# SBUF layout of the whole trunk: tile families regrouped into separate pools, with spacer pools and a padded constant tile

A Trainium2 kernel in Tile, reviewed for correctness before it was run.

## The reference

~~~python
import jax, jax.numpy as jnp
from jax import lax
import numpy as np
D_MODEL = 1024
BATCH = 1
SEQ = 256
DEPTH = 2
HEAD_DIM = 64
N_HEADS = D_MODEL // HEAD_DIM
N_SB_HEADS = N_HEADS // 2
N_MOBA_HEADS = N_HEADS - N_SB_HEADS
N_FOX_HEADS = N_HEADS
Q_BLOCK = 128
MOBA_BLOCK = 256
MOBA_TOPK = 3
ROPE_THETA = 10000.0
MEM_LEN = 256
XA_HEADS = 4
XA_HEAD_DIM = 64
XA_DIM = XA_HEADS * XA_HEAD_DIM
D_FF = 2816
CONV_WIDTH = 3
RMS_EPS = 1e-6
NEG_INF = -1e9
N_EVEN = (DEPTH + 1) // 2
N_ODD = DEPTH // 2
kernel_name = "hybrid_stickbreak_moba_fox_convffn"
def rmsnorm(x, g):
    xf = x.astype(jnp.float32)
    y = xf * lax.rsqrt(jnp.mean(xf * xf, axis=-1, keepdims=True) + RMS_EPS)
    return (y * g.astype(jnp.float32)).astype(x.dtype)
def rope(x, positions):
    half = HEAD_DIM // 2
    inv_freq = ROPE_THETA ** (-jnp.arange(half, dtype=jnp.float32) / half)
    ang = positions.astype(jnp.float32)[:, None, :, None] * inv_freq
    cos, sin = jnp.cos(ang), jnp.sin(ang)
    xf = x.astype(jnp.float32)
    x1, x2 = xf[..., :half], xf[..., half:]
    return jnp.concatenate([x1 * cos - x2 * sin, x2 * cos + x1 * sin], axis=-1).astype(x.dtype)
def to_chunks(a):
    B, H, S = a.shape[:3]
    a = a.reshape((B, H, S // Q_BLOCK, Q_BLOCK) + a.shape[3:])
    return jnp.moveaxis(a, 2, 0)
def from_chunks(o):
    n, B, H, qb, dh = o.shape
    return jnp.moveaxis(o, 0, 2).reshape(B, H, n * qb, dh)
def stick_breaking_attention(q, k, v):
    S, dh = q.shape[2], q.shape[3]
    scale = dh ** -0.5
    key_pos = jnp.arange(S)
    def block(args):
        qb, start = args
        z = jnp.einsum('bhtd,bhsd->bhts', qb, k).astype(jnp.float32) * scale
        qpos = start + jnp.arange(Q_BLOCK)
        past = key_pos[None, :] < qpos[:, None]
        log_beta = jax.nn.log_sigmoid(z)
        log_1mb = jnp.where(past, log_beta - z, 0.0)
        tail = lax.cumsum(log_1mb, axis=3, reverse=True) - log_1mb
        a = jnp.where(past, jnp.exp(log_beta + tail), 0.0)
        return jnp.einsum('bhts,bhsd->bhtd', a.astype(v.dtype), v)
    starts = jnp.arange(S // Q_BLOCK) * Q_BLOCK
    return from_chunks(lax.map(block, (to_chunks(q), starts)))
def moba_attention(q, k, v):
    B, H, S, dh = q.shape
    scale = dh ** -0.5
    nb = -(-S // MOBA_BLOCK)
    pad = nb * MOBA_BLOCK - S
    kb = jnp.pad(k, ((0, 0), (0, 0), (0, pad), (0, 0))).reshape(B, H, nb, MOBA_BLOCK, dh)
    vb = jnp.pad(v, ((0, 0), (0, 0), (0, pad), (0, 0))).reshape(B, H, nb, MOBA_BLOCK, dh)
    k_mean = jnp.mean(kb.astype(jnp.float32), axis=3)
    n_sel = min(MOBA_TOPK, nb)
    bi = jnp.arange(B)[:, None, None, None]
    hi = jnp.arange(H)[None, :, None, None]
    blk_ids = jnp.arange(nb)
    def block(args):
        qb, start = args
        own = start // MOBA_BLOCK
        qpos = start + jnp.arange(Q_BLOCK)
        gate = jnp.einsum('bhtd,bhnd->bhtn', qb.astype(jnp.float32), k_mean)
        gate = jnp.where(blk_ids < own, gate, NEG_INF)
        _, idx = lax.top_k(gate, n_sel)
        valid = jnp.arange(n_sel) < own
        kg = kb[bi, hi, idx]
        vg = vb[bi, hi, idx]
        s_sel = jnp.einsum('bhtd,bhtnkd->bhtnk', qb, kg).astype(jnp.float32) * scale
        s_sel = jnp.where(valid[:, None], s_sel, NEG_INF).reshape(B, H, Q_BLOCK, n_sel * MOBA_BLOCK)
        k_own = lax.dynamic_index_in_dim(kb, own, axis=2, keepdims=False)
        v_own = lax.dynamic_index_in_dim(vb, own, axis=2, keepdims=False)
        s_own = jnp.einsum('bhtd,bhkd->bhtk', qb, k_own).astype(jnp.float32) * scale
        own_pos = own * MOBA_BLOCK + jnp.arange(MOBA_BLOCK)
        s_own = jnp.where(own_pos[None, :] <= qpos[:, None], s_own, NEG_INF)
        p = jax.nn.softmax(jnp.concatenate([s_sel, s_own], axis=-1), axis=-1).astype(v.dtype)
        p_sel = p[..., :n_sel * MOBA_BLOCK].reshape(B, H, Q_BLOCK, n_sel, MOBA_BLOCK)
        p_own = p[..., n_sel * MOBA_BLOCK:]
        return (jnp.einsum('bhtnk,bhtnkd->bhtd', p_sel, vg)
                + jnp.einsum('bhtk,bhkd->bhtd', p_own, v_own))
    starts = jnp.arange(S // Q_BLOCK) * Q_BLOCK
    return from_chunks(lax.map(block, (to_chunks(q), starts)))
def forgetting_attention(q, k, v, log_f):
    S, dh = q.shape[2], q.shape[3]
    scale = dh ** -0.5
    key_pos = jnp.arange(S)
    c = lax.cumsum(log_f, axis=2)
    def block(args):
        qb, cb, start = args
        qpos = start + jnp.arange(Q_BLOCK)
        s = (jnp.einsum('bhtd,bhsd->bhts', qb, k).astype(jnp.float32) * scale
             + cb[..., None] - c[:, :, None, :])
        s = jnp.where(key_pos[None, :] <= qpos[:, None], s, NEG_INF)
        p = jax.nn.softmax(s, axis=-1).astype(v.dtype)
        return jnp.einsum('bhts,bhsd->bhtd', p, v)
    starts = jnp.arange(S // Q_BLOCK) * Q_BLOCK
    return from_chunks(lax.map(block, (to_chunks(q), to_chunks(c), starts)))
def split_heads(a, n_heads):
    B, S, _ = a.shape
    return a.reshape(B, S, n_heads, HEAD_DIM).transpose(0, 2, 1, 3)
def merge_heads(o):
    B, H, S, dh = o.shape
    return o.transpose(0, 2, 1, 3).reshape(B, S, H * dh)
def sb_moba_mixer(h, positions, w_in, w_out):
    qkv = h @ w_in
    q = split_heads(qkv[..., :D_MODEL], N_HEADS)
    k = split_heads(qkv[..., D_MODEL:2 * D_MODEL], N_HEADS)
    v = split_heads(qkv[..., 2 * D_MODEL:], N_HEADS)
    o_sb = stick_breaking_attention(q[:, :N_SB_HEADS], k[:, :N_SB_HEADS], v[:, :N_SB_HEADS])
    o_moba = moba_attention(rope(q[:, N_SB_HEADS:], positions),
                            rope(k[:, N_SB_HEADS:], positions), v[:, N_SB_HEADS:])
    return merge_heads(jnp.concatenate([o_sb, o_moba], axis=1)) @ w_out
def fox_mixer(h, w_in, b_f, w_out):
    proj = h @ w_in
    q = split_heads(proj[..., :D_MODEL], N_FOX_HEADS)
    k = split_heads(proj[..., D_MODEL:2 * D_MODEL], N_FOX_HEADS)
    v = split_heads(proj[..., 2 * D_MODEL:3 * D_MODEL], N_FOX_HEADS)
    f_logit = (proj[..., 3 * D_MODEL:] + b_f).astype(jnp.float32)
    log_f = jax.nn.log_sigmoid(f_logit).transpose(0, 2, 1)
    return merge_heads(forgetting_attention(q, k, v, log_f)) @ w_out
def memory_cross_attention(h, mem_h, w_q, w_kv, w_out):
    B, S, _ = h.shape
    M = mem_h.shape[1]
    q = (h @ w_q).reshape(B, S, XA_HEADS, XA_HEAD_DIM)
    kv = (mem_h @ w_kv).reshape(B, M, 2, XA_HEADS, XA_HEAD_DIM)
    k, v = kv[:, :, 0], kv[:, :, 1]
    s = jnp.einsum('bshd,bmhd->bhsm', q, k).astype(jnp.float32) * (XA_HEAD_DIM ** -0.5)
    p = jax.nn.softmax(s, axis=-1).astype(h.dtype)
    o = jnp.einsum('bhsm,bmhd->bshd', p, v).reshape(B, S, XA_DIM)
    return o @ w_out
def conv_ffn(h, w_up, conv_w, conv_b, w_down):
    S = h.shape[1]
    u = h @ w_up
    up = jnp.pad(u, ((0, 0), (CONV_WIDTH - 1, 0), (0, 0)))
    c = conv_b
    for i in range(CONV_WIDTH):
        c = c + up[:, i:i + S] * conv_w[i]
    gate, val = c[..., :D_FF], c[..., D_FF:]
    return (jax.nn.silu(gate) * val) @ w_down
def setup_inputs(seed: int = 0) -> dict:
    key = jax.random.key(seed)
    ks = jax.random.split(key, 24)
    nrm = lambda k, shape, s: jax.random.normal(k, shape, jnp.float32) * s
    D = D_MODEL
    positions = jnp.broadcast_to(jnp.arange(SEQ, dtype=jnp.int32)[None, :], (BATCH, SEQ))
    fox_b_f = (jnp.broadcast_to(jnp.linspace(1.0, 4.0, N_FOX_HEADS, dtype=jnp.float32), (N_ODD, N_FOX_HEADS))
               + nrm(ks[9], (N_ODD, N_FOX_HEADS), 0.1))
    return {
        "x": nrm(ks[0], (BATCH, SEQ, D), 1.0),
        "mem": nrm(ks[1], (BATCH, MEM_LEN, D), 1.0),
        "positions": positions,
        "norm_mix_g": 1.0 + nrm(ks[2], (DEPTH, D), 0.02),
        "norm_xa_g": 1.0 + nrm(ks[3], (DEPTH, D), 0.02),
        "norm_mem_g": 1.0 + nrm(ks[4], (DEPTH, D), 0.02),
        "norm_ffn_g": 1.0 + nrm(ks[5], (DEPTH, D), 0.02),
        "ab_w_in": nrm(ks[6], (N_EVEN, D, 3 * D), D ** -0.5),
        "ab_w_out": nrm(ks[7], (N_EVEN, D, D), D ** -0.5),
        "fox_w_in": nrm(ks[8], (N_ODD, D, 3 * D + N_FOX_HEADS), D ** -0.5),
        "fox_b_f": fox_b_f,
        "fox_w_out": nrm(ks[10], (N_ODD, D, D), D ** -0.5),
        "xa_w_q": nrm(ks[11], (DEPTH, D, XA_DIM), D ** -0.5),
        "xa_w_kv": nrm(ks[12], (DEPTH, D, 2 * XA_DIM), D ** -0.5),
        "xa_w_out": nrm(ks[13], (DEPTH, XA_DIM, D), XA_DIM ** -0.5),
        "ffn_w_up": nrm(ks[14], (DEPTH, D, 2 * D_FF), D ** -0.5),
        "ffn_conv_w": nrm(ks[15], (DEPTH, CONV_WIDTH, 2 * D_FF), CONV_WIDTH ** -0.5),
        "ffn_conv_b": nrm(ks[16], (DEPTH, 2 * D_FF), 0.02),
        "ffn_w_down": nrm(ks[17], (DEPTH, D_FF, D), D_FF ** -0.5),
        "final_norm_g": 1.0 + nrm(ks[18], (D,), 0.02),
    }
def reference(x, mem, positions, norm_mix_g, norm_xa_g, norm_mem_g, norm_ffn_g,
              ab_w_in, ab_w_out, fox_w_in, fox_b_f, fox_w_out,
              xa_w_q, xa_w_kv, xa_w_out, ffn_w_up, ffn_conv_w, ffn_conv_b, ffn_w_down,
              final_norm_g):
    h = x
    for layer in range(DEPTH):
        n = layer // 2
        hn = rmsnorm(h, norm_mix_g[layer])
        if layer % 2 == 0:
            h = h + sb_moba_mixer(hn, positions, ab_w_in[n], ab_w_out[n])
        else:
            h = h + fox_mixer(hn, fox_w_in[n], fox_b_f[n], fox_w_out[n])
        h = h + memory_cross_attention(rmsnorm(h, norm_xa_g[layer]), rmsnorm(mem, norm_mem_g[layer]),
                                       xa_w_q[layer], xa_w_kv[layer], xa_w_out[layer])
        h = h + conv_ffn(rmsnorm(h, norm_ffn_g[layer]), ffn_w_up[layer], ffn_conv_w[layer],
                         ffn_conv_b[layer], ffn_w_down[layer])
    return rmsnorm(h, final_norm_g)
_drawn_inputs = setup_inputs
def setup_inputs(seed=0):
    import zlib
    import numpy as np
    out = dict(_drawn_inputs(seed))
    spreads = {}
    factors = {'norm_mix_g': 3.379,
     'norm_xa_g': 8.0,
     'norm_mem_g': 8.0,
     'norm_ffn_g': 2.732,
     'ffn_conv_b': 2.902,
     'final_norm_g': 2.9}
    for name, (base, spread) in spreads.items():
        noise = np.random.default_rng([zlib.crc32(name.encode()), seed]).standard_normal(out[name].shape)
        drawn = base * np.exp(spread * noise) if base else spread * noise
        out[name] = __import__('jax').numpy.asarray(drawn.astype(out[name].dtype))
    for name, factor in factors.items():
        out[name] = (out[name] * factor).astype(out[name].dtype)
    return out
~~~

## The kernel before

This version passed the check below.

~~~python
from contextlib import ExitStack
import numpy as np
import concourse.bass as bass
import concourse.tile as tile
from concourse import mybir
from concourse._compat import with_exitstack
F32 = mybir.dt.float32
F32R = mybir.dt.float32r
BF16 = mybir.dt.bfloat16
I32 = mybir.dt.int32
AF = mybir.ActivationFunctionType
ALU = mybir.AluOpType
AX = mybir.AxisListType
P = 128
T = 256
D = 1024
KD = D // P
DH = 64
DFF = 2816
KF = DFF // P
BLK = 1024
WARM = 9
RAW = 4
LATER = -200
LATE = ((2, 3), (2, 2), (2, 2))
EPS = 1e-6
SCALE = DH ** -0.5
MASKED = -1e30
G_MIX, G_XA, G_MEM, G_FFN, G_FIN = 0, 16, 32, 48, 64
C_CONV = 72
C_BF = C_CONV + 2 * 4 * 2 * KF
C_FREQ = C_BF + 1
N_SMALL = C_FREQ + 1
K_ID, K_ONE, K_TRI, K_NONE, K_ROT, K_MASK = 0, 128, 256, 384, 512, 640
N_CONST = 640 + 128 + 384
DOWN = ((0, 8), (8, 15), (15, 22))
TWO_PI = 6.283185307179586
MAGIC = 12582912.0
def _pieces():
    rest, out = TWO_PI, []
    for bits in (8, 8, 8, 24):
        e = int(np.floor(np.log2(rest)))
        q = 2.0 ** (e - bits + 1)
        c = float(np.floor(rest / q) * q)
        out.append(c)
        rest -= c
    return out
class Block:
    def __init__(self, hi, lo):
        self.hi = hi
        self.lo = lo
@with_exitstack
def trunk(ctx: ExitStack, tc: tile.TileContext, a: dict, out: bass.AP):
    nc = tc.nc
    pool = lambda name, bufs=1, **kw: ctx.enter_context(tc.tile_pool(name=name, bufs=bufs, **kw))
    cst = pool("cst")
    wraw = pool("wraw", 7)
    wsp = pool("wsp", 5)
    act = pool("act", 1)
    tmp = pool("tmp", 2)
    psA = pool("psA", 2, space=bass.MemoryType.PSUM)
    psS = pool("psS", 4, space=bass.MemoryType.PSUM)
    psO = pool("psO", 1, space=bass.MemoryType.PSUM)
    psM = pool("psM", 1, space=bass.MemoryType.PSUM)
    NX, NG, NP = 8, 16, 12
    def bank(pl, tag, width=512):
        return pl.tile([P, 512], F32, tag=tag, name=tag)[:, :width]
    def accA():
        return bank(psA, "acc", T)
    def accS():
        return bank(psS, "sc", T)
    def order(later, earlier):
        tc.add_manual_dep(later.ins, earlier.ins.name,
                          mybir.DependencyInfo(mybir.DependencyClass.NoSync, mybir.DependencyReason.DATA),
                          reason="order")
    fences = []
    def fence(skip, on_act, on_dve):
        fences.append([skip, on_act, on_dve])
    def block(src, cols=BLK, pieces=2):
        raw = wraw.tile([P, BLK], F32, tag="raw", name="raw")
        hi = wsp.tile([P, BLK], F32R, tag="whi", name="whi")
        lo = wsp.tile([P, BLK], F32R, tag="wlo", name="wlo")
        nc.sync.dma_start(raw[:, :cols], src)
        step = cols // pieces
        for c in range(0, cols, step):
            s = slice(c, c + step)
            i = nc.scalar.activation(hi[:, s], raw[:, s], AF.Copy)
            j = nc.vector.tensor_sub(lo[:, s], raw[:, s], hi[:, s].bitcast(F32))
            for skip, on_act, on_dve in fences:
                if -4 < skip <= 0:
                    order(i, on_act)
                    order(j, on_dve)
        for f in fences:
            f[0] -= 1
        return Block(hi, lo)
    h2 = [act.tile([P, 2 * T], F32, tag=f"h{k}", name=f"h{k}") for k in range(KD // 2)]
    h = [h2[k // 2][:, (k % 2) * T:(k % 2 + 1) * T] for k in range(KD)]
    small = cst.tile([P, N_SMALL], F32, name="small")
    const = cst.tile([P, N_CONST], F32, name="const")
    raw0 = wraw.tile([P, BLK], F32, tag="raw", name="raw")
    nc.sync.dma_start(small[:, :C_CONV], a["small"][:, :C_CONV])
    for k in range(KD // 2):
        s = slice(k * 2 * P, (k + 1) * 2 * P)
        nc.sync.dma_start(raw0[:, s], a["ab_in"][0][:, s])
        nc.sync.dma_start(h2[k], a["x"][:, k * 2 * T:(k + 1) * 2 * T])
    ident = const[:, K_ID:K_ID + P]
    signs = cst.tile([P, 2 * P], F32R, name="signs")
    tri, negones = signs[:, :P], signs[:, P:]
    ones = const[:, K_ONE:K_ONE + P]
    rot = const[:, K_ROT:K_ROT + P]
    half = cst.tile([P, 2], F32, name="half")
    nc.gpsimd.memset(half, -0.5)
    cmask = const[:, K_MASK + P:K_MASK + P + 384]
    masks = cst.tile([P, 2 * P], BF16, name="masks")
    identb, strict = masks[:, :P], masks[:, P:]
    def late_constants():
        nc.sync.dma_start(const[:, T:], a["const"][:, T:])
        nc.sync.dma_start(small[:, C_CONV:], a["small"][:, C_CONV:])
        nc.vector.tensor_copy(signs, const[:, K_TRI:K_TRI + 2 * P])
        nc.vector.tensor_copy(identb, ident)
        nc.vector.tensor_copy(strict, const[:, K_MASK:K_MASK + P])
    def col(c):
        return small[:, c:c + 1]
    def split_ps(ps, hi, lo):
        nc.scalar.activation(hi, ps, AF.Copy)
        nc.vector.tensor_sub(lo, ps, hi.bitcast(F32))
    def split_scaled(src, g, hi, lo):
        return (nc.scalar.activation(hi, src, AF.Copy, scale=g),
                nc.vector.scalar_tensor_tensor(lo, src, g, hi.bitcast(F32), op0=ALU.mult, op1=ALU.subtract))
    def act_pair(tag, bufs):
        return (act.tile([P, T], F32R, tag=tag + "h", name=tag + "h", bufs=bufs),
                act.tile([P, T], F32R, tag=tag + "l", name=tag + "l", bufs=bufs))
    def normed(src, g0, tag, bufs, skip=None):
        res = []
        for k in range(KD):
            hi, lo = act_pair(tag, bufs)
            i = split_scaled(src[k], col(g0 + k), hi, lo)
            res.append((hi, lo))
        if skip is not None:
            fence(skip, *i)
        return res
    def first_split():
        hi = wsp.tile([P, BLK], F32R, tag="whi", name="whi")
        lo = wsp.tile([P, BLK], F32R, tag="wlo", name="wlo")
        res = []
        for k in range(KD):
            if k % 2 == 0:
                s = slice(k * P, (k + 2) * P)
                nc.scalar.activation(hi[:, s], raw0[:, s], AF.Copy)
                nc.vector.tensor_sub(lo[:, s], raw0[:, s], hi[:, s].bitcast(F32))
            res.append(act_pair("x", NX))
            split_scaled(h[k], col(G_MIX + k), *res[k])
        return Block(hi, lo), res
    def warm_up():
        w = tmp.tile([P, 512], BF16, tag="rt", name="warm", bufs=2)
        nc.vector.memset(w, 0.0)
        ps = bank(psM, "misc")
        for _ in range(WARM):
            nc.tensor.matmul(ps, w[:, :P], w, start=True, stop=True)
    class Stats:
        def __init__(self, keep=""):
            self.n, self.keep = 0, keep
            self.acc = self.row = self.col = None
        def add(self, t):
            sq = tmp.tile([P, T], F32, tag="sq", name="sq", bufs=3)
            nc.scalar.activation(sq, t, AF.Square)
            self.n += 1
            if self.n == KD:
                self.parts = [self.acc, sq]
            else:
                if self.acc is not None:
                    nc.gpsimd.tensor_tensor(sq, sq, self.acc, op=ALU.add)
                self.acc = sq
        def add_wide(self, t):
            sq = tmp.tile([P, 2 * T], F32, tag="wide", name="sq", bufs=5)
            nc.scalar.activation(sq, t, AF.Square)
            if self.acc is not None:
                nc.vector.tensor_add(sq, sq, self.acc)
            self.acc = sq
            self.parts = [sq[:, :T], sq[:, T:]]
        def sums(self, row=True):
            ps = bank(psM, "misc")
            for t in range(2):
                for i, p in enumerate(self.parts):
                    nc.tensor.matmul(ps[:, 2 * t:2 * t + 1], p[:, t * P:(t + 1) * P], ones[:, 0:1], start=i == 0,
                                     stop=i == 1)
            ms = tmp.tile([P, 2], F32, tag="ms", name="ms")
            nc.vector.tensor_scalar(ms, ps[:, 0:4:2], 1.0 / D, EPS, op0=ALU.mult, op1=ALU.add)
            bufs = 1 if self.keep else 2
            self.col = act.tile([P, 2], F32, tag="rcol" + self.keep, name="rcol", bufs=bufs)
            nc.gpsimd.tensor_tensor(self.col, ms, half, op=ALU.pow)
            if not row:
                return
            self.dg = tmp.tile([P, T], F32, tag="diag", name="diag", bufs=1)
            for t in range(2):
                nc.vector.tensor_scalar(self.dg[:, t * P:(t + 1) * P], ident, self.col[:, t:t + 1], None, op0=ALU.mult)
        def spread(self):
            ps = bank(psM, "misc")
            nc.tensor.matmul(ps[:, :T], ones, self.dg, start=True, stop=True)
            bufs = 1 if self.keep else 2
            self.row = act.tile([P, T], F32, tag="rrow" + self.keep, name="rrow", bufs=bufs)
            nc.scalar.copy(self.row, ps[:, :T])
    def proj(b, off, xs, ps, first=True, last=True, m=P, hooks={}):
        n = 0
        for k, (xh, xl) in enumerate(xs):
            s = slice(off + k * m, off + k * m + m)
            end = last and k == len(xs) - 1
            for w, x in ((b.hi, xh), (b.hi, xl), (b.lo, xh)):
                nc.tensor.matmul(ps[:m], w[:, s], x, start=first and n == 0, stop=end and w is b.lo)
                n += 1
                if n in hooks:
                    hooks[n]()
        return ps
    def proj_nat(bs, xs, t, ps, hooks={}):
        s = slice(t * P, (t + 1) * P)
        n = 0
        for k, (xh, xl) in enumerate(xs):
            b = bs[k // 4]
            w = slice((k % 4) * T, (k % 4 + 1) * T)
            for x, y in ((xh, b.hi), (xh, b.lo), (xl, b.hi)):
                nc.tensor.matmul(ps, x[:, s], y[:, w], start=n == 0, stop=n == 3 * KD - 1)
                n += 1
                if n in hooks:
                    hooks[n]()
        return ps
    def evac_row(ps, st, tag, bufs, scaled):
        x = tmp.tile([P, T], F32, tag=tag, name=tag, bufs=bufs)
        if scaled:
            nc.vector.scalar_tensor_tensor(x, ps, SCALE, st.row, op0=ALU.mult, op1=ALU.mult)
        else:
            nc.vector.tensor_mul(x, ps, st.row)
        return x
    def evac_col(ps, st, t, tag, bufs):
        x = tmp.tile([P, T], F32, tag=tag, name=tag, bufs=bufs)
        nc.scalar.activation(x, ps, AF.Copy, scale=st.col[:, t:t + 1])
        return x
    def part():
        return act.tile([P, T], F32R, tag="part", name="part", bufs=NP)
    HALF = (slice(0, DH), slice(DH, P))
    def split_q(x, skip=None):
        res = []
        for n in range(2):
            y, own, far = part(), HALF[n], HALF[1 - n]
            i = nc.scalar.activation(y[own], x[own], AF.Copy)
            j = nc.vector.tensor_sub(y[far], x[own], y[own].bitcast(F32))
            res.append(y)
        if skip is not None:
            fence(skip, i, j)
        return res
    def split_k(x):
        res, lo = [], part()
        for i in range(2):
            y, own, far = part(), HALF[i], HALF[1 - i]
            nc.scalar.activation(y[own], x[own], AF.Copy)
            nc.vector.tensor_copy(y[far], x[own])
            nc.vector.tensor_sub(lo[own], x[own], y[own].bitcast(F32))
            res.append(y)
        return res, lo
    ADD = dict(start=False, stop=True, skip_group_check=True)
    class Stick:
        def __init__(self, i, q, k):
            self.q, self.k, self.lo, self.own = q[i], k[0][i], k[1], HALF[i]
        def products(self):
            z = self.z = bank(psS, "sc", 384)
            q, k, lo, own = self.q, self.k, self.lo, self.own
            nc.tensor.matmul(z[:, 0:T], k[:, 0:P], q[:, 0:T], start=True, stop=True)
            nc.tensor.matmul(z[:, T:384], k[:, P:T], q[:, P:T], **ADD)
            yield
            nc.tensor.matmul(z[:, 0:T], lo[own, 0:P], q[own, 0:T], **ADD)
            yield
            nc.tensor.matmul(z[:, T:384], lo[own, P:T], q[own, P:T], **ADD)
            yield
            for c in (0, T):
                nc.tensor.matmul(z[:, c:c + P], identb, strict, **ADD)
        def scores(self):
            z = self.z
            e = tmp.tile([P, 384], F32, tag="s1", name="s1", bufs=2)
            nc.scalar.activation(e, z, AF.Abs)
            nc.scalar.activation(e, e, AF.Exp, scale=-1.0)
            nc.scalar.activation(e, e, AF.Ln, bias=1.0)
            nc.vector.scalar_tensor_tensor(e, z, 0.0, e, op0=ALU.max, op1=ALU.add)
            self.sp = [tmp.tile([P, 384], F32R, tag="s2", name="s2", bufs=4) for _ in range(2)]
            nc.scalar.activation(self.sp[0], e, AF.Copy)
            nc.vector.tensor_sub(self.sp[1], e, self.sp[0].bitcast(F32))
        def weigh(self):
            z = self.z
            for sp in self.sp:
                nc.tensor.matmul(z[:, 0:T], tri, sp[:, 0:T], **ADD)
                nc.tensor.matmul(z[:, T:384], tri, sp[:, T:384], **ADD)
            for sp in self.sp:
                nc.tensor.matmul(z[:, P:T], negones, sp[:, T:384], **ADD)
            self.pt = tmp.tile([P, 384], F32, tag="pt", name="pt", bufs=3)
            self.last = nc.scalar.activation(self.pt, z, AF.Exp)
    class Soft:
        def __init__(self, i, q, k, decay=None):
            if isinstance(k, tuple):
                self.q, self.k, self.lo, self.own = q[i], k[0][i], k[1], HALF[i]
            else:
                self.q, self.k, self.lo = q[HALF[i]], k[HALF[i]], None
            self.decay = decay
        CUT = ((slice(P, 384), slice(P, T), T), (slice(0, P), slice(0, P), P))
        def products(self):
            s = self.s = bank(psS, "sc", 384)
            q, k, lo = self.q, self.k, self.lo
            for i, (c, qs, n) in enumerate(self.CUT):
                nc.tensor.matmul(s[:, c], q[:, qs], k[:, 0:n], start=i == 0, stop=True, skip_group_check=True)
                if lo is None:
                    yield
            for c, qs, n in self.CUT:
                if lo is None:
                    break
                yield
                own = self.own
                nc.tensor.matmul(s[:, c], q[own, qs], lo[own, 0:n], **ADD)
            for c, qs, n in self.CUT:
                if self.decay is not None:
                    nc.tensor.matmul(s[:, c], self.decay[0][:, qs], self.decay[1][:, 0:n], **ADD)
        def scores(self):
            s, cut = self.s, self.CUT
            mx = tmp.tile([P, 2], F32, tag="mx", name="mx", bufs=3)
            sm = tmp.tile([P, 2], F32, tag="sm", name="sm", bufs=3)
            p = self.p = tmp.tile([P, 384], F32, tag="s2", name="s2", bufs=4)
            for i, (c, _, n) in enumerate(cut):
                nc.vector.tensor_tensor_reduce(p[:, c], s[:, c], cmask[:, c], 1.0, -3.0e38, op0=ALU.add, op1=ALU.max,
                                               accum_out=mx[:, i:i + 1])
            nc.vector.tensor_scalar(mx, mx, -1.0, None, op0=ALU.mult)
            for i, (c, _, _) in enumerate(cut):
                nc.scalar.activation(p[:, c], p[:, c], AF.Exp, bias=mx[:, i:i + 1], accum_out=sm[:, i:i + 1])
            nc.vector.reciprocal(sm, sm)
            for i, (c, _, _) in enumerate(cut):
                nc.vector.tensor_scalar(p[:, c], p[:, c], sm[:, i:i + 1], None, op0=ALU.mult)
        def weigh(self):
            for c in (0, P, T):
                nc.tensor.transpose(self.s[:, c:c + P], self.p[:, c:c + P], ident)
            self.pt = tmp.tile([P, 384], F32, tag="pt", name="pt", bufs=3)
            nc.scalar.copy(self.pt, self.s)
    def both_products(heads):
        steps = [hd.products() for hd in heads]
        while steps:
            steps = [i for i in steps if next(i, i) is not i]
    def heads_out(heads, v, vc):
        po = bank(psO, "po", T)
        for m, (q, c) in enumerate(((slice(0, T), slice(0, T)), (slice(P, T), slice(T, 384)))):
            for i, hd in enumerate(heads):
                nc.tensor.matmul(po[i * DH:(i + 1) * DH, q], v[m][:, vc + i * DH:vc + (i + 1) * DH], hd.pt[:, c],
                                 start=m == 0, stop=m == 1)
        pr = act_pair("g", NG)
        split_ps(po, *pr)
        return pr
    sin = cst.tile([P, T], F32, name="sin")
    cos = cst.tile([P, T], F32, name="cos")
    def rope_angles():
        f = lambda n, dt=F32: act.tile([P, T], dt, tag="gh", name=n, bufs=NG)
        pi, ang, kk, kh = f("ri", I32), f("ra"), f("rk"), f("rh")
        nc.sync.dma_start(pi, a["positions"].partition_broadcast(P))
        eng = nc.vector
        yield
        eng.tensor_copy(ang, pi)
        eng.tensor_scalar(ang, ang, col(C_FREQ), None, op0=ALU.mult)
        for parts in (True, False):
            yield
            eng.tensor_scalar(kk, ang, 1.0 / TWO_PI, MAGIC, op0=ALU.mult, op1=ALU.add)
            eng.tensor_scalar(kk, kk, -MAGIC, None, op0=ALU.add)
            if parts:
                eng.tensor_scalar(kh, kk, MAGIC * 2048.0, -MAGIC * 2048.0, op0=ALU.add, op1=ALU.add)
                eng.tensor_tensor(kk, kk, kh, op=ALU.subtract)
            for c in _pieces():
                yield
                for n in (kh, kk) if parts else (kk,):
                    eng.scalar_tensor_tensor(ang, n, -c, ang, op0=ALU.mult, op1=ALU.add)
        yield
        pi_f = float(np.nextafter(np.float32(np.pi), np.float32(0)))
        eng.tensor_scalar(ang, ang, pi_f, -pi_f, op0=ALU.min, op1=ALU.max)
        angles.append(ang)
    angles = []
    def rope_tables(prev):
        i = nc.scalar.activation(sin, angles[0], AF.Sin)
        order(i, prev)
        order(nc.scalar.activation(cos, angles[0], AF.Sin, scale=0.5), i)
        nc.vector.tensor_tensor(cos, cos, cos, op=ALU.mult)
        nc.vector.tensor_scalar(cos, cos, -2.0, 1.0, op0=ALU.mult, op1=ALU.add)
    def rope(xs):
        ps = bank(psM, "misc")
        for i, x in enumerate(xs):
            nc.tensor.matmul(ps[:, i * T:(i + 1) * T], rot, x, start=True, stop=True)
        for i, x in enumerate(xs):
            t = tmp.tile([P, T], F32, tag="rt", name="rt", bufs=2)
            nc.vector.tensor_mul(t, ps[:, i * T:(i + 1) * T], sin)
            nc.gpsimd.tensor_tensor(x, x, cos, op=ALU.mult)
            nc.vector.tensor_add(x, x, t)
    def decay_rows(ps, st):
        f = lambda n: act.tile([P, T], F32, tag="gh", name=n, bufs=NG)[:16]
        x, e, u, w, one, c = (f(f"f{n}") for n in "xeuw1c")
        nc.gpsimd.memset(one, 1.0)
        nc.vector.tensor_mul(x, ps[:16], st.row[:16])
        nc.vector.tensor_scalar(x, x, small[:16, C_BF:C_BF + 1], None, op0=ALU.add)
        nc.scalar.activation(e, x, AF.Abs)
        nc.scalar.activation(e, e, AF.Exp, scale=-1.0)
        nc.vector.tensor_scalar(u, e, 1.0, None, op0=ALU.add)
        nc.scalar.activation(w, u, AF.Ln)
        nc.vector.scalar_tensor_tensor(u, u, -1.0, e, op0=ALU.add, op1=ALU.subtract)
        nc.vector.tensor_sub(w, w, u)
        nc.vector.scalar_tensor_tensor(x, x, 0.0, w, op0=ALU.min, op1=ALU.subtract)
        nc.vector.tensor_tensor_scan(c, one, x, 0.0, op0=ALU.mult, op1=ALU.add)
        pos, neg = (tmp.tile([P, 3, T], BF16, tag="s2", name=n, bufs=4)[:16] for n in ("pos", "neg"))
        for i in range(3):
            nc.vector.tensor_copy(pos[:, i], c)
            if i < 2:
                nc.vector.tensor_sub(c, c, pos[:, i])
        nc.vector.tensor_scalar(neg, pos, -1.0, None, op0=ALU.mult)
        ct = tmp.tile([P, 4, T], BF16, tag="ct", name="ct", bufs=1)
        cs = tmp.tile([P, 4, T], BF16, tag="cs", name="cs", bufs=1)
        nc.gpsimd.memset(ct, 1.0)
        nc.gpsimd.memset(cs, 1.0)
        for g in range(4):
            for i in range(3):
                nc.sync.dma_start(ct[32 * g + i:32 * g + i + 1], pos[4 * g:4 * g + 4, i])
                nc.sync.dma_start(cs[32 * g + 3 + i:32 * g + 4 + i], neg[4 * g:4 * g + 4, i])
        def rows(hd):
            s = slice(32 * (hd // 4), 32 * (hd // 4) + 6)
            return ct[s, hd % 4], cs[s, hd % 4]
        return rows
    def residual(j, ps, stats):
        nc.vector.tensor_add(h[j], ps, h[j])
        stats.add(h[j])
    class Pipe:
        def __init__(self):
            self.due = []
            self.now = 0
        def at(self, delay, fn):
            self.due.append((self.now + delay, fn))
        def tick(self):
            self.now += 1
            run = [d for d in self.due if d[0] <= self.now]
            self.due = [d for d in self.due if d[0] > self.now]
            for _, fn in run:
                fn()
    mem = Stats("m")
    memT = [cst.tile([P, T], F32, name=f"mem{k}") for k in range(KD)]
    def mixer(layer, st):
        if layer == 0:
            b0, xs = first_split()
            for t in h2:
                st.add_wide(t)
        else:
            xs = normed(h, G_MIX + 8, "x", NX, 3)
        w, w_out = (a["ab_in"], a["ab_out"]) if layer == 0 else (a["fox_in"], a["fox_out"])
        pipe = Pipe()
        outs = [None] * 8
        decay = None
        last = [0]
        def launch(pr, q, k, v, extra):
            turn = layer == 0 and pr >= 4
            late, wd = LATE[layer + 1 if layer or pr > 3 else 0]
            late = max(late + extra, last[0] + 2 - pipe.now)
            last[0] = pipe.now + late
            if turn:
                pipe.at(late - 1, lambda: rope((q, k)))
            heads = []
            if not turn:
                qs, ks = split_q(q), split_k(k)
            def scores():
                qk = (q, k) if turn else (qs, ks)
                for i in range(2):
                    if layer == 0 and pr < 4:
                        heads.append(Stick(i, *qk))
                    else:
                        heads.append(Soft(i, *qk, decay and decay(2 * pr + i)))
                both_products(heads)
                for hd in heads:
                    hd.scores()
            def weigh():
                for hd in heads:
                    hd.weigh()
            def outp():
                outs[pr] = heads_out(heads, v, (pr % 2) * P)
                if layer == 0 and pr == 3:
                    rope_tables(heads[1].last)
            pipe.at(late, scores)
            pipe.at(late + wd, weigh)
            pipe.at(late + wd + 1, outp)
        for g in range(4):
            def pair(i, hooks=({}, {})):
                wi = w[6 * g + 4 * i:6 * g + 4 * i + 2]
                q = proj(block(wi[0]), 0, xs, accA(), hooks=hooks[0])
                if hooks[0]:
                    return q, lambda: proj(block(wi[1]), 0, xs, accA(), hooks=hooks[1])
                q = evac_row(q, st, "q", 3, True)
                pipe.tick()
                k = evac_row(proj(block(wi[1]), 0, xs, accA()), st, "k", 3, False)
                pipe.tick()
                return q, k
            if g == 0 and layer == 0:
                pq = proj(b0, 0, xs, accA())
                b = block(w[1])
                nc.sync.dma_start(const[:, :T], a["const"][:, :T])
                pk = proj(b, 0, xs, accA(), hooks={20: st.sums})
                b = [block(w[2]), block(w[3])]
                pv = [proj_nat(b, xs, 0, accS(), hooks={14: st.spread})]
                late_constants()
                nc.scalar.preload_act_table_set("natural_log_exp_and_others")
                q, k = evac_row(pq, st, "q", 3, True), evac_row(pk, st, "k", 3, False)
                steps = rope_angles()
                next(steps)
                for i in range(12):
                    pipe.at(3 + i // 2, lambda: next(steps, None))
            elif g == 0:
                f = proj(block(a["fox_f"], 8 * 16), 0, xs, bank(psO, "po", T), m=16, hooks={18: st.sums})
                q, more = pair(0, ({12: st.spread}, {}))
                decay = decay_rows(f, st)
                k = more()
                q, k = evac_row(q, st, "q", 3, True), evac_row(k, st, "k", 3, False)
            else:
                q, k = pair(0)
            if layer == 0 and g == 1:
                for i in range(KD):
                    nc.sync.dma_start(memT[i], a["mem"][:, i * T:(i + 1) * T])
                    mem.add(memT[i])
                pipe.at(2, mem.sums)
                pipe.at(3, mem.spread)
            v = []
            launch(2 * g, q, k, v, {(1, 0): 4, (0, 2): 4}.get((layer, g), 0))
            if layer or g:
                b = [block(w[6 * g + 2]), block(w[6 * g + 3])]
                pv = []
            for t in range(2):
                ps = pv[t] if t < len(pv) else proj_nat(b, xs, t, accA())
                v.append(evac_col(ps, st, t, "v", 4))
                pipe.tick()
            if g == 3:
                ms = normed(memT, G_MEM + 8 * layer, "g", NG)
            q, k = pair(1)
            launch(2 * g + 1, q, k, v, 0)
        ks = mem_keys(layer, ms, pipe)
        nst = Stats()
        open_ = []
        j = 0
        while j < 4:
            b = block(w_out[j])
            n = min(7, sum(o is not None for o in outs))
            open_.append((j, b, n, proj(b, 0, outs[:n], (accA, accA, accS, accS)[j](), last=False)))
            j += 1
            pipe.tick()
        assert not pipe.due
        for i, b, n, ps in open_:
            proj(b, n * P, outs[n:], ps, first=False)
            residual(i, ps, nst)
        for i in range(j, KD):
            residual(i, proj(block(w_out[i]), 0, outs, accA()), nst)
        return nst, ms, ks
    def mem_keys(layer, ms, pipe):
        ks = []
        for i in range(2):
            ks.append(split_k(evac_row(proj(block(a["xa_k"][layer, i]), 0, ms, accA()), mem, "mk", 2, False)))
            pipe.tick()
        return ks
    class Cross:
        def __init__(self, i, q, k):
            self.q, self.k, self.lo, self.own = q[i], k[0][i], k[1], HALF[i]
        def products(self):
            s = self.s = bank(psS, "sc")
            for t in range(2):
                nc.tensor.matmul(s[:, t * T:(t + 1) * T], self.q[:, t * P:(t + 1) * P], self.k, start=t == 0,
                                 stop=True, skip_group_check=True)
            for t in range(2):
                yield
                nc.tensor.matmul(s[:, t * T:(t + 1) * T], self.q[self.own, t * P:(t + 1) * P], self.lo[self.own],
                                 **ADD)
        def scores(self):
            s = self.s
            mx = tmp.tile([P, 2], F32, tag="mx", name="mx", bufs=3)
            sm = tmp.tile([P, 2], F32, tag="sm", name="sm", bufs=3)
            nc.vector.tensor_reduce(mx, s.rearrange("p (t m) -> p t m", t=2), AX.X, ALU.max, negate=True)
            p = self.p = tmp.tile([P, 512], F32, tag="wide", name="xp", bufs=5)
            cut = [slice(t * T, (t + 1) * T) for t in range(2)]
            for t, c in enumerate(cut):
                nc.scalar.activation(p[:, c], s[:, c], AF.Exp, bias=mx[:, t:t + 1], accum_out=sm[:, t:t + 1])
            nc.vector.reciprocal(sm, sm)
            for t, c in enumerate(cut):
                nc.vector.tensor_scalar(p[:, c], p[:, c], sm[:, t:t + 1], None, op0=ALU.mult)
        def weigh(self):
            for t in range(2):
                for m in range(2):
                    nc.tensor.transpose(self.s[:, m * T + t * P:m * T + (t + 1) * P],
                                        self.p[:, t * T + m * P:t * T + (m + 1) * P], ident)
            self.pt = tmp.tile([P, 512], F32, tag="wide", name="xpt", bufs=5)
            nc.scalar.copy(self.pt, self.s)
    def cross(layer, st, ms, ks):
        xs = normed(h, G_XA + 8 * layer, "x", NX, 2)
        q0 = proj(block(a["xa_q"][layer, 0]), 0, xs, accA(), hooks={18: st.sums})
        hd = [None] * 4
        def first():
            st.spread()
            q = split_q(evac_row(q0, st, "mq", 2, True), 2)
            hd[0:2] = [Cross(i, q, ks[0]) for i in range(2)]
        q1 = proj(block(a["xa_q"][layer, 1]), 0, xs, accA(), hooks={12: first})
        q = split_q(evac_row(q1, st, "mq", 2, True))
        hd[2:4] = [Cross(i, q, ks[1]) for i in range(2)]
        both_products(hd[:2])
        hd[0].scores()
        hd[1].scores()
        b = [block(a["xa_v"][layer, i]) for i in range(2)]
        v = [evac_col(proj_nat(b, ms, 0, accA()), mem, 0, "mv", 2)]
        both_products(hd[2:])
        hd[2].scores()
        hd[3].scores()
        hd[0].weigh()
        hd[1].weigh()
        v.append(evac_col(proj_nat(b, ms, 1, accA()), mem, 1, "mv", 2))
        def outp(pr):
            po = bank(psM, "misc", T) if pr else bank(psO, "po", T)
            for m in range(2):
                for i in range(2):
                    c = slice((2 * pr + i) * DH, (2 * pr + i + 1) * DH)
                    nc.tensor.matmul(po[i * DH:(i + 1) * DH], v[m][:, c], hd[2 * pr + i].pt[:, m * T:(m + 1) * T],
                                     start=m == 0, stop=m == 1)
            r = act_pair("g", NG)
            split_ps(po, *r)
            return r
        hd[2].weigh()
        hd[3].weigh()
        outs = [outp(0), outp(1)]
        nst = Stats()
        b = [block(a["xa_o"][layer, i]) for i in range(2)]
        part = lambda j, ps, k: proj(b[j // 4], ((j % 4) * 2 + k) * P, [outs[k]], ps, first=k == 0, last=k == 1)
        acc = [part(j, (accA, accA, accS, accS)[j](), 0) for j in range(4)]
        for j in range(KD):
            if j >= 4:
                acc.append(part(j, (accA, accA, accS, accS)[j % 4](), 0))
            residual(j, part(j, acc[j], 1), nst)
        return nst
    def ffn(layer, st):
        xs = normed(h, G_FFN + 8 * layer, "x", NX, 2)
        gs = []
        base = C_CONV + layer * 4 * 2 * KF
        def renorm():
            tags = [(t, n) for t, n in (("q", 3), ("k", 3), ("v", 4), ("mk", 2), ("mq", 2), ("mv", 2)) for _ in range(n)]
            for k in range(KD):
                t = tmp.tile([P, T], F32, tag="sq", name="hr", bufs=3)
                nc.gpsimd.tensor_tensor(t, h[k], st.row, op=ALU.mult)
                hi, lo = (tmp.tile([P, T], F32R, tag=t_, name="xn", bufs=n) for t_, n in tags[2 * k:2 * k + 2])
                split_scaled(t, col(G_FFN + 8 * layer + k), hi, lo)
                xn.append((hi, lo))
        xn = []
        def glu(f, u, c, pss):
            for i in range(2):
                j = base + (i * KF + f) * 4
                o = i * T
                x = pss[i]
                if f < RAW:
                    x = u[:, o:o + T]
                    nc.vector.tensor_mul(x, pss[i], st.row)
                nc.scalar.activation(c[:, o:o + T], x, AF.Identity, scale=col(j + 2), bias=col(j + 3))
                for d in (1, 2):
                    nc.vector.scalar_tensor_tensor(c[:, o + d:o + T], x[:, 0:T - d], col(j + 2 - d),
                                                   c[:, o + d:o + T], op0=ALU.mult, op1=ALU.add)
            gate, val = c[:, 0:T], c[:, T:2 * T]
            nc.scalar.activation(gate, gate, AF.Silu)
            nc.vector.tensor_mul(gate, gate, val)
            pr = (part(), part()) if f < NP // 2 else act_pair("g", NG)
            split_ps(gate, *pr)
            gs.append(pr)
        n = 0
        first = [accA(), accS()]
        fb = [block(a["up"][layer, i], pieces=1) for i in range(2)]
        for k in range(KD):
            for i in range(2):
                proj(fb[i], k * P, xs[k:k + 1], first[i], first=k == 0, last=k == KD - 1)
        for f in range(KF):
            u = tmp.tile([P, 2 * T], F32, tag="wide", name="u", bufs=5) if f < RAW else None
            c = tmp.tile([P, 2 * T], F32, tag="wide", name="c", bufs=5)
            pss = []
            for i in range(2):
                if f == 0:
                    pss.append(first[i])
                    continue
                hooks = ({6: st.sums}, {6: st.spread})[i] if f == 1 else {}
                acc = (accS, accA, accS)[n % 3]()
                n += 1
                pss.append(proj(block(a["up"][layer, 2 * f + i], pieces=1), 0, xs if f < RAW else xn, acc, hooks=hooks))
            if f == 0:
                held = u, c, pss
                continue
            for args in ([(0,) + held] if f == 1 else []) + [(f, u, c, pss)]:
                with tc.high_priority(offset=LATER if f < 6 else 0):
                    glu(*args)
            if f == 1:
                renorm()
        nst = Stats()
        pending = None
        for j in range(KD):
            ps = accA()
            for i, (k0, k1) in enumerate(DOWN):
                b = block(a["down"][layer, j, :, k0 * P:k1 * P], (k1 - k0) * P, pieces=1)
                proj(b, 0, gs[k0:k1], ps, first=i == 0, last=k1 == KF)
                if pending and i == 0:
                    pending()
            residual(j, ps, nst)
            if layer == 1:
                pending = final_tile(j)
        if pending:
            nst.sums(row=False)
            pending()
        return nst
    fin = []
    def final_tile(j):
        hg = tmp.tile([P, T], F32, tag="rt", name="hg", bufs=2)
        nc.vector.tensor_scalar(hg, h[j], col(G_FIN + j), None, op0=ALU.mult)
        def turn():
            if not fin:
                fin.extend(bank(psS, "sc") for _ in range(4))
            for t in range(2):
                o = (j % 4) * P
                nc.tensor.transpose(fin[2 * t + j // 4][:, o:o + P], hg[:, t * P:(t + 1) * P], ident)
        return turn
    with tc.manual_schedule(engines={mybir.EngineType.PE}):
        warm_up()
        st = Stats()
        for layer in range(2):
            st, ms, ks = mixer(layer, st)
            st = cross(layer, st, ms, ks)
            st = ffn(layer, st)
        for i in range(4):
            t, c = i // 2, (i % 2) * 512
            o = tmp.tile([P, 2 * T], F32, tag="wide", name="out", bufs=5)
            if i % 2:
                nc.scalar.activation(o, fin[i], AF.Copy, scale=st.col[:, t:t + 1])
            else:
                nc.vector.tensor_scalar(o, fin[i], st.col[:, t:t + 1], None, op0=ALU.mult)
            nc.sync.dma_start(out[t * P:(t + 1) * P, c:c + 512], o)
def _layout(inp):
    c = np.ascontiguousarray
    def kt(w):
        return w.reshape(w.shape[0] // P, P, w.shape[1]).transpose(1, 0, 2)
    def tiles(w, js):
        k = kt(w)
        return np.concatenate([k[:, :, j * P:(j + 1) * P].reshape(P, -1) for j in js], axis=1)
    def qkv(w):
        k = kt(w)
        out = []
        for g in range(4):
            out += [tiles(w, [j]) for j in (2 * g, KD + 2 * g)]
            out += [k[:, i:i + 4, 2 * D + g * T:2 * D + (g + 1) * T].reshape(P, -1) for i in (0, 4)]
            out += [tiles(w, [j]) for j in (2 * g + 1, KD + 2 * g + 1)]
        return c(np.stack(out))
    d = {}
    d["x"] = c(kt(inp["x"][0].T).reshape(P, -1))
    d["mem"] = c(kt(inp["mem"][0].T).reshape(P, -1))
    d["positions"] = c(inp["positions"][0])
    d["ab_in"] = qkv(inp["ab_w_in"][0])
    fox = inp["fox_w_in"][0]
    d["fox_in"] = qkv(fox[:, :3 * D])
    d["fox_f"] = c(kt(fox[:, 3 * D:]).reshape(P, -1))
    for n, w in (("ab_out", inp["ab_w_out"][0]), ("fox_out", inp["fox_w_out"][0])):
        d[n] = c(np.stack([tiles(w, [j]) for j in range(KD)]))
    st = lambda f, ws: c(np.stack([np.stack(f(w)) for w in ws]))
    d["xa_q"] = st(lambda w: [tiles(w, [j]) for j in range(2)], inp["xa_w_q"])
    d["xa_k"] = st(lambda w: [tiles(w, [j]) for j in range(2)], inp["xa_w_kv"])
    d["xa_v"] = st(lambda w: [kt(w[:, T:])[:, i:i + 4].reshape(P, -1) for i in (0, 4)], inp["xa_w_kv"])
    d["xa_o"] = st(lambda w: [tiles(w, range(i, i + 4)) for i in (0, 4)], inp["xa_w_out"])
    d["up"] = st(lambda w: [tiles(w, [i * KF + f]) for f in range(KF) for i in range(2)], inp["ffn_w_up"])
    d["down"] = st(lambda w: [tiles(w, [j]) for j in range(KD)], inp["ffn_w_down"])
    small = np.zeros((P, N_SMALL), np.float32)
    vec = lambda v: v.reshape(-1, P).T
    for base, n in ((G_MIX, "norm_mix_g"), (G_XA, "norm_xa_g"), (G_MEM, "norm_mem_g"), (G_FFN, "norm_ffn_g")):
        for l in range(2):
            small[:, base + 8 * l:base + 8 * l + 8] = vec(inp[n][l])
    small[:, G_FIN:G_FIN + 8] = vec(inp["final_norm_g"])
    for l in range(2):
        for i in range(4):
            v = inp["ffn_conv_w"][l, i] if i < 3 else inp["ffn_conv_b"][l]
            small[:, C_CONV + l * 8 * KF + i:C_CONV + (l + 1) * 8 * KF:4] = vec(v)
    small[:16, C_BF] = inp["fox_b_f"][0]
    freq = (10000.0 ** (-np.arange(DH // 2) / (DH // 2))).astype(np.float32)
    small[:, C_FREQ] = np.tile(freq, 4)
    d["small"] = small
    const = np.zeros((P, N_CONST), np.float32)
    i = np.arange(P)
    const[:, K_ID:K_ID + P] = np.eye(P)
    const[:, K_TRI:K_TRI + P] = np.where(i[:, None] >= i[None, :], -1.0, 0.0)
    const[:, K_NONE:K_NONE + P] = -1.0
    const[:, K_ONE:K_ONE + P] = 1.0
    for m in range(P):
        if m % DH < DH // 2:
            const[m + DH // 2, K_ROT + m] = -1.0
        else:
            const[m - DH // 2, K_ROT + m] = 1.0
    const[:, K_MASK:K_MASK + P] = np.where(i[:, None] >= i[None, :], MASKED, 0.0)
    for j in (P, P + T):
        const[:, K_MASK + j:K_MASK + j + P] = np.where(i[:, None] >= i[None, :], 0.0, MASKED)
    d["const"] = const
    return d
def kernel(**inputs):
    import concourse.bacc as bacc
    from concourse.bass_utils import run_bass_kernel_spmd
    inp = {k: np.asarray(v) for k, v in inputs.items()}
    arrays = _layout(inp)
    nc = bacc.Bacc("TRN2", target_bir_lowering=False, num_devices=1)
    aps = {n: nc.dram_tensor(n, v.shape, mybir.dt.from_np(v.dtype), kind="ExternalInput").ap()
           for n, v in arrays.items()}
    out = nc.dram_tensor("out", (T, D), F32, kind="ExternalOutput").ap()
    with tile.TileContext(nc) as tc:
        trunk(tc, aps, out)
    r = run_bass_kernel_spmd(nc, [arrays], core_ids=[0])
    return r.results[0]["out"].reshape(1, T, D)
~~~

## The change

The change controls where each family of tiles lands in an SBUF partition without altering the arithmetic. The q/k/v evacuations, the split "part" tiles, the normalised inputs and the small per-row statistics each get a pool of their own: `qkv`, `parts`, `xin` and `tiny`. Spacer pools made by `shift(n)` offset those families from one another by 32 or 64 bytes. `small` is widened to `PAD_SMALL` columns and `half` is placed beside it, so that `const` and the full-width tiles behind it begin at a chosen address, while the 8-byte tiles move to the end where they cannot disturb the alignment.

~~~diff
--- before.py
+++ after.py
@@ -30,8 +30,9 @@
 C_CONV = 72
 C_BF = C_CONV + 2 * 4 * 2 * KF
 C_FREQ = C_BF + 1
 N_SMALL = C_FREQ + 1
+PAD_SMALL = (2048 - 128 - 32) // 4
 K_ID, K_ONE, K_TRI, K_NONE, K_ROT, K_MASK = 0, 128, 256, 384, 512, 640
 N_CONST = 640 + 128 + 384
 DOWN = ((0, 8), (8, 15), (15, 22))
 TWO_PI = 6.283185307179586
@@ -53,12 +54,24 @@
 def trunk(ctx: ExitStack, tc: tile.TileContext, a: dict, out: bass.AP):
     nc = tc.nc
     pool = lambda name, bufs=1, **kw: ctx.enter_context(tc.tile_pool(name=name, bufs=bufs, **kw))
     cst = pool("cst")
+    def shift(n):
+        pool(f"shift{len(shifts)}").tile([P, n // 4], F32, name=f"shift{len(shifts)}")
+        shifts.append(n)
+    shifts = []
     wraw = pool("wraw", 7)
+    act = pool("act", 1)
+    shift(64)
+    qkv = pool("qkv", 1)
+    shift(32)
+    parts = pool("parts", 1)
+    shift(32)
+    xin = pool("xin", 1)
+    shift(64)
     wsp = pool("wsp", 5)
-    act = pool("act", 1)
     tmp = pool("tmp", 2)
+    tiny = pool("tiny", 2)
     psA = pool("psA", 2, space=bass.MemoryType.PSUM)
     psS = pool("psS", 4, space=bass.MemoryType.PSUM)
     psO = pool("psO", 1, space=bass.MemoryType.PSUM)
     psM = pool("psM", 1, space=bass.MemoryType.PSUM)
@@ -94,9 +107,10 @@
             f[0] -= 1
         return Block(hi, lo)
     h2 = [act.tile([P, 2 * T], F32, tag=f"h{k}", name=f"h{k}") for k in range(KD // 2)]
     h = [h2[k // 2][:, (k % 2) * T:(k % 2 + 1) * T] for k in range(KD)]
-    small = cst.tile([P, N_SMALL], F32, name="small")
+    small = cst.tile([P, PAD_SMALL], F32, name="small")
+    half = cst.tile([P, 2], F32, name="half")
     const = cst.tile([P, N_CONST], F32, name="const")
     raw0 = wraw.tile([P, BLK], F32, tag="raw", name="raw")
     nc.sync.dma_start(small[:, :C_CONV], a["small"][:, :C_CONV])
     for k in range(KD // 2):
@@ -107,16 +121,15 @@
     signs = cst.tile([P, 2 * P], F32R, name="signs")
     tri, negones = signs[:, :P], signs[:, P:]
     ones = const[:, K_ONE:K_ONE + P]
     rot = const[:, K_ROT:K_ROT + P]
-    half = cst.tile([P, 2], F32, name="half")
     nc.gpsimd.memset(half, -0.5)
     cmask = const[:, K_MASK + P:K_MASK + P + 384]
     masks = cst.tile([P, 2 * P], BF16, name="masks")
     identb, strict = masks[:, :P], masks[:, P:]
     def late_constants():
         nc.sync.dma_start(const[:, T:], a["const"][:, T:])
-        nc.sync.dma_start(small[:, C_CONV:], a["small"][:, C_CONV:])
+        nc.sync.dma_start(small[:, C_CONV:N_SMALL], a["small"][:, C_CONV:])
         nc.vector.tensor_copy(signs, const[:, K_TRI:K_TRI + 2 * P])
         nc.vector.tensor_copy(identb, ident)
         nc.vector.tensor_copy(strict, const[:, K_MASK:K_MASK + P])
     def col(c):
@@ -127,10 +140,11 @@
     def split_scaled(src, g, hi, lo):
         return (nc.scalar.activation(hi, src, AF.Copy, scale=g),
                 nc.vector.scalar_tensor_tensor(lo, src, g, hi.bitcast(F32), op0=ALU.mult, op1=ALU.subtract))
     def act_pair(tag, bufs):
-        return (act.tile([P, T], F32R, tag=tag + "h", name=tag + "h", bufs=bufs),
-                act.tile([P, T], F32R, tag=tag + "l", name=tag + "l", bufs=bufs))
+        pl = xin if tag == "x" else act
+        return (pl.tile([P, T], F32R, tag=tag + "h", name=tag + "h", bufs=bufs),
+                pl.tile([P, T], F32R, tag=tag + "l", name=tag + "l", bufs=bufs))
     def normed(src, g0, tag, bufs, skip=None):
         res = []
         for k in range(KD):
             hi, lo = act_pair(tag, bufs)
@@ -183,12 +197,12 @@
             for t in range(2):
                 for i, p in enumerate(self.parts):
                     nc.tensor.matmul(ps[:, 2 * t:2 * t + 1], p[:, t * P:(t + 1) * P], ones[:, 0:1], start=i == 0,
                                      stop=i == 1)
-            ms = tmp.tile([P, 2], F32, tag="ms", name="ms")
+            ms = tiny.tile([P, 2], F32, tag="ms", name="ms")
             nc.vector.tensor_scalar(ms, ps[:, 0:4:2], 1.0 / D, EPS, op0=ALU.mult, op1=ALU.add)
             bufs = 1 if self.keep else 2
-            self.col = act.tile([P, 2], F32, tag="rcol" + self.keep, name="rcol", bufs=bufs)
+            self.col = tiny.tile([P, 2], F32, tag="rcol" + self.keep, name="rcol", bufs=bufs)
             nc.gpsimd.tensor_tensor(self.col, ms, half, op=ALU.pow)
             if not row:
                 return
             self.dg = tmp.tile([P, T], F32, tag="diag", name="diag", bufs=1)
@@ -223,20 +237,20 @@
                 if n in hooks:
                     hooks[n]()
         return ps
     def evac_row(ps, st, tag, bufs, scaled):
-        x = tmp.tile([P, T], F32, tag=tag, name=tag, bufs=bufs)
+        x = qkv.tile([P, T], F32, tag=tag, name=tag, bufs=bufs)
         if scaled:
             nc.vector.scalar_tensor_tensor(x, ps, SCALE, st.row, op0=ALU.mult, op1=ALU.mult)
         else:
             nc.vector.tensor_mul(x, ps, st.row)
         return x
     def evac_col(ps, st, t, tag, bufs):
-        x = tmp.tile([P, T], F32, tag=tag, name=tag, bufs=bufs)
+        x = qkv.tile([P, T], F32, tag=tag, name=tag, bufs=bufs)
         nc.scalar.activation(x, ps, AF.Copy, scale=st.col[:, t:t + 1])
         return x
     def part():
-        return act.tile([P, T], F32R, tag="part", name="part", bufs=NP)
+        return parts.tile([P, T], F32R, tag="part", name="part", bufs=NP)
     HALF = (slice(0, DH), slice(DH, P))
     def split_q(x, skip=None):
         res = []
         for n in range(2):
@@ -316,10 +330,10 @@
                 if self.decay is not None:
                     nc.tensor.matmul(s[:, c], self.decay[0][:, qs], self.decay[1][:, 0:n], **ADD)
         def scores(self):
             s, cut = self.s, self.CUT
-            mx = tmp.tile([P, 2], F32, tag="mx", name="mx", bufs=3)
-            sm = tmp.tile([P, 2], F32, tag="sm", name="sm", bufs=3)
+            mx = tiny.tile([P, 2], F32, tag="mx", name="mx", bufs=3)
+            sm = tiny.tile([P, 2], F32, tag="sm", name="sm", bufs=3)
             p = self.p = tmp.tile([P, 384], F32, tag="s2", name="s2", bufs=4)
             for i, (c, _, n) in enumerate(cut):
                 nc.vector.tensor_tensor_reduce(p[:, c], s[:, c], cmask[:, c], 1.0, -3.0e38, op0=ALU.add, op1=ALU.max,
                                                accum_out=mx[:, i:i + 1])
@@ -567,10 +581,10 @@
                 nc.tensor.matmul(s[:, t * T:(t + 1) * T], self.q[self.own, t * P:(t + 1) * P], self.lo[self.own],
                                  **ADD)
         def scores(self):
             s = self.s
-            mx = tmp.tile([P, 2], F32, tag="mx", name="mx", bufs=3)
-            sm = tmp.tile([P, 2], F32, tag="sm", name="sm", bufs=3)
+            mx = tiny.tile([P, 2], F32, tag="mx", name="mx", bufs=3)
+            sm = tiny.tile([P, 2], F32, tag="sm", name="sm", bufs=3)
             nc.vector.tensor_reduce(mx, s.rearrange("p (t m) -> p t m", t=2), AX.X, ALU.max, negate=True)
             p = self.p = tmp.tile([P, 512], F32, tag="wide", name="xp", bufs=5)
             cut = [slice(t * T, (t + 1) * T) for t in range(2)]
             for t, c in enumerate(cut):
@@ -637,9 +651,9 @@
             tags = [(t, n) for t, n in (("q", 3), ("k", 3), ("v", 4), ("mk", 2), ("mq", 2), ("mv", 2)) for _ in range(n)]
             for k in range(KD):
                 t = tmp.tile([P, T], F32, tag="sq", name="hr", bufs=3)
                 nc.gpsimd.tensor_tensor(t, h[k], st.row, op=ALU.mult)
-                hi, lo = (tmp.tile([P, T], F32R, tag=t_, name="xn", bufs=n) for t_, n in tags[2 * k:2 * k + 2])
+                hi, lo = (qkv.tile([P, T], F32R, tag=t_, name="xn", bufs=n) for t_, n in tags[2 * k:2 * k + 2])
                 split_scaled(t, col(G_FFN + 8 * layer + k), hi, lo)
                 xn.append((hi, lo))
         xn = []
         def glu(f, u, c, pss):
~~~

## The check

The check is the build for the chip, then a run in the instruction-level simulator with its race detector on. The run must end, and the outputs must be finite and agree with the reference within bounds. The ways it can end:

A. it passes
B. a data race: two accesses to the same memory (SBUF, PSUM or DRAM) that nothing orders, a PSUM bank conflict among them
C. a semaphore race: a wait that different increments can meet, or an increment or clear that is not ordered with a wait and can change what the wait sees
D. deadlock or hang: instructions wait on each other for ever, whether the build finds the cycle, the simulator stops, or the run times out
E. NaN or inf turns up in an output or on the way
F. wrong values: finite, but they differ from the reference by more than the check allows
G. a read of memory that was never written or still holds another tile's data, or an access out of bounds
H. the build refuses the kernel: no space, an operand or instruction that the hardware rules do not allow, or a check of the builder such as low-precision accumulation
I. the chip stops the program with an error

## The review, before the run

No instruction changes its engine, order or operand shape. The risk lies in space, slot sharing, name capture and the spacers.

**SBUF space.** Bytes per partition, with tiles rounded up to 32 bytes:
- `cst`: 1888 + 32 + 4608 + 1024 + 512 + 2048 + 8192 = 18304.
- `wraw`: 7 × 4096 = 28672.
- `act`: 8192 (h) + 32768 (gh, gl) + 3072 (rrow, rrowm) = 44032.
- `qkv`: 16 × 1024 = 16384. `parts`: 12288. `xin`: 16384. `wsp`: 40960.
- `tmp`: rt 2048, sq 3072, wide 10240, diag 1024, s1 3072, s2 6144, pt 4608, ct and cs 4096, which is 34304.
- `tiny`: 11 slots of 32, which is 352. Spacers: 192.

The sum is 211872. The old layout took 211520, so growth is 352 bytes: 160 for the wider `small` and 192 for spacers. The Trainium skill's SBUF page puts the usable partition at about 208 KiB, or 212992. About 1.1 KB remains. The `- 128` in `PAD_SMALL` suggests some 128 bytes reserved ahead of `cst`, and that fits too.

**Slot sharing.** A tag split over two pools would lose its rotation.
- `q`, `k`, `v`, `mk`, `mq`, `mv` are requested in `evac_row`, `evac_col` and `renorm`. All three now use `qkv`, with the same bufs, so `xn` still reuses those 16 slots.
- `xh` and `xl` come only through `act_pair("x", ...)`, now in `xin`.
- `gh` stays in `act` for `act_pair("g", ...)`, `rope_angles` and `decay_rows`.
- `part` has a single allocation site.
- `mx` and `sm` moved in both `Soft` and `Cross`. `ms` and `rcol` have one site each, and `tiny` defaults to 2 bufs as `tmp` did.

Slot counts and first-write order are unchanged, so no new slot cycle appears.

**Name capture.** The new pool `parts` shares its name with `for parts in (True, False)` in `rope_angles`. That loop variable is local to the generator, so `part()` still sees the pool. `self.parts` is an attribute. `cross` has a local `part` lambda, but its `split_q` call resolves the trunk's `part`. `_layout` has its own `qkv` in another scope. `shifts` is bound before the first `shift(64)`.

**The padded `small`.** `N_SMALL` is 72 + 352 + 2 = 426 and `PAD_SMALL` is 472. The late load is now `small[:, C_CONV:N_SMALL]`, 354 columns against 354 in DRAM. The first load covers columns 0–71. The highest column read is `C_FREQ` = 425, so the 46 padding columns are never read.

**`half`.** Its tile is created earlier, and `nc.gpsimd.memset(half, -0.5)` still precedes the `pow` in code order. It keeps its own tag.

**Alignment.** Every offset is a multiple of 32 bytes. The skill's SBUF page asks only for a multiple of the element size.

**Races and semaphores.** Tile adds the waits for the accesses that it sees. Pools stay open until the end of `trunk`, so no two pools share bytes. PSUM pools, `manual_schedule`, `order` and the fences are untouched. Partition starts are unchanged, so cross-quadrant cases are as before.

**Numerics.** No scale, dtype or accumulation flag changes.

**Least trusted place.** `pool(f"shift{...}").tile([P, n // 4], F32, ...)` creates tiles that nothing writes or reads. If Tile insisted that each tile get a slot before its release, the build could refuse. A tile takes its slot at first write, so an untouched tile should hold nothing and block nobody. If the allocator skipped it, only the offset would vanish, and correctness does not depend on it. The `name=` argument gives each spacer its own tag, as for `mem{k}`.

Chances: A 91%, B 1%, C 0.5%, D 1.5%, E 0.5%, F 1%, G 1%, H 3%, I 0.5%.

Forecast: A.

## The result

The version passed the check. It also gave the right result on a Trainium2 chip.

## Which parts matter

Each of these was run through the same check:

- the change without its part at lines 118 to 132 (from `nc.sync.dma_start(small[:, C_CONV:], a["small"][:, C_CONV:])`) of the kernel before: was refused by the build ("AssertionError: in_.size() = 45312, out.size() = 51200 in_.shape = (128, 354), out.shape = (128, 400) /   line 816, in kernel: trunk(tc, aps, out) /   line 733, in trunk: st, ms, ks = mixer(layer, st)")
- the change without its part at lines 187 to 227 (from `ms = tmp.tile([P, 2], F32, tag="ms", name="ms")`) of the kernel before: was refused by the build ("ValueError: Not enough space for pool "tmp" with 43.5625 kb per partition, max_allocated=0 in MemoryType.SB. There was 34.6875 kb per partition left /   Pool allocated at kernel.py:56 /   line 817, in kernel: trunk(tc, aps, out)")
- the change without its part at lines 320 to 641 (from `mx = tmp.tile([P, 2], F32, tag="mx", name="mx", bufs=3)`) of the kernel before: was refused by the build ("ValueError: Not enough space for pool "tmp" with 49.6875 kb per partition, max_allocated=0 in MemoryType.SB. There was 34.78125 kb per partition left /   Pool allocated at kernel.py:56 /   line 817, in kernel: trunk(tc, aps, out)")

## Why

The change moves tiles to other addresses and leaves the arithmetic alone. The points at risk are whether everything still fits, whether every tag still has one home, and whether the widened constant tile is loaded with matching shapes.

**Space.** The build's messages let the margin be counted. In the run without the part starting at line 187, `ms` and `evac_row` stay in `tmp`, while `renorm` still asks `qkv` for the same tags. `q`, `k`, `mk` and `mq` then have slots twice: 3 + 3 + 2 + 2 tiles of 1024 bytes. With two 32-byte `ms` slots, `tmp` would be 34304 + 10240 + 64 = 44608 bytes, exactly the printed 43.5625 kb.

In the run without the part starting at line 320, `renorm` asks `tmp` for all 16 tiles, and `mx` and `sm` add six slots of 32 bytes. That gives 34304 + 16384 + 192 = 50880, exactly 49.6875 kb. Both sums put the passing `tmp` at 34304 bytes.

That second message says 34.78125 kb was left when `tmp` was placed, which is 35616 bytes. The first says 34.6875 kb, 96 bytes less, because `rcol` was back in `act` with its three slots. So the full change leaves 35616 − 34304 = 1312 bytes after `tmp`, and 960 after the 352 bytes of `tiny`.

**One home per tag.** The slip these runs show is a half-finished move. A tag requested from two pools takes its full `bufs` in each. With 960 bytes to spare, even one duplicated [P, T] fp32 tile of 1024 bytes would not fit. The passing version moves all three sites together: `evac_row`, `evac_col` and the `hi, lo` line of `renorm` use `qkv`. `act_pair` sends every "x" tile to `xin`, and `part()` is the only site of its tag. Slot counts and first-write order therefore match the version before, and no new wait over slots arises.

**The padded `small`.** `PAD_SMALL` is 472 and `N_SMALL` is 426. The late load must stop at the real width: `small[:, C_CONV:N_SMALL]`, 354 columns against 354. Without that part the destination ran to the padded end, and the build refused it with `in_.shape = (128, 354), out.shape = (128, 400)`. The 46 extra columns are never written. The highest column read is `C_FREQ`, 425, so no unwritten byte is read.

**Spacers and names.** `shift(n)` makes tiles that nothing writes or reads, and the build accepted them. `for parts in (True, False)` in `rope_angles` binds a local name, so `part()` still sees the pool.

**Not settled.** The runs do not show that the spacers really occupy their bytes. The 96 + 96 bytes can be counted into the total, but 160 bytes below 208 KiB then remain unexplained; the 128 in `PAD_SMALL` fits most of that. The line 118 part also contains the `act_pair` edit, and the refusal came from the load, so the effect of undoing `act_pair` alone is not run. Leaving out the spacers, or the move of `half`, is also not run. Nothing shows whether the new addresses make the kernel faster.

## On a chip

The version also gave the right result on a Trainium2 chip, so correctness there rests on that run. The Trainium skill's PSUM page says that the `has_written` bits persist between kernels; the change touches no PSUM tile or matmul flag. What the new addresses do to running time on the chip is shown by nothing here.

## The review in hindsight

The forecast was right, and the deciding steps were the byte count and the check of every request site per tag. Its figure of 34304 bytes for `tmp` is confirmed exactly by both space messages, and its comparison of "354 columns against 354" is the very point on which a partial version was refused.

Two small flaws remain. "About 1.1 KB remains" is somewhat high: the messages give 960 bytes, 160 fewer than the review's sum leaves, and what takes those bytes is not settled.

The review also wrote that "A tag split over two pools would lose its rotation." Nothing disproves that, but the runs show a more immediate consequence: the second pool takes a full second set of slots, and here the build refused the kernel for space. Setting its own margin of 1120 bytes beside the 2048 bytes of the smallest moved [P, T] tag, which has two slots, would have shown that, and would have made the slot check a space check as well.

The spacers were named as the least trusted place with 3% on a refusal. The build accepted them.

## What to carry to other kernels

When tiles move between pools, list every request site of each tag and move them together, because a tag requested from two pools is paid for twice. Sum the bytes per partition, rounding each tile up to a multiple of 32 bytes, and compare the remainder with the size of one slot of the moved tags; the true remainder can be smaller than the sum says, here by 160 bytes. When a tile is widened for padding, bound every open-ended slice of it that meets a DRAM tensor, and check that no read reaches the padding.
